# A change to a kernel

A Trainium2 kernel in Tile for eight cores. Each change is traced through the code before it is run; then its result is given, and at the end why.

## The inputs

From the reference program:

~~~python
D_MODEL = 1024
BATCH = 1
SEQ = 512
DEPTH = 1
N_META = 16
RET_HEADS = 4
RET_QK_DIM = D_MODEL // RET_HEADS
RET_WIDTH = 2 * D_MODEL
RET_V_DIM = RET_WIDTH // RET_HEADS
RET_CHUNK = 64
GLA_HEADS = 4
GLA_K_DIM = (D_MODEL // 2) // GLA_HEADS
GLA_WIDTH = D_MODEL
GLA_V_DIM = GLA_WIDTH // GLA_HEADS
GLA_GATE_RANK = 16
GLA_GATE_TAU = 16.0
GLA_CHUNK = 16
ROPE_BASE = 10000.0
EPS = 1e-6
IN_SIZES = (RET_HEADS * RET_QK_DIM, RET_HEADS * RET_QK_DIM, RET_WIDTH, RET_WIDTH,
            GLA_HEADS * GLA_K_DIM, GLA_HEADS * GLA_K_DIM, GLA_WIDTH, GLA_WIDTH,
            GLA_GATE_RANK, D_MODEL, D_MODEL)
IN_COLS = sum(IN_SIZES)
kernel_name = "hybrid_retention_gla_gated_merge"
_drawn_inputs = setup_float32
def setup_float32(seed: int = 0) -> dict:
    key = jax.random.key(0)
    ks = jax.random.split(key, 12)
    f = jnp.float32
    gk_dim = GLA_HEADS * GLA_K_DIM
    return {
        "x": jax.random.normal(ks[0], (BATCH, SEQ, D_MODEL), f),
        "meta_tokens": jax.random.normal(ks[1], (N_META, D_MODEL), f),
        "norm_gain": 1.0 + 0.02 * jax.random.normal(ks[2], (DEPTH, D_MODEL), f),
        "w_in": jax.random.normal(ks[3], (DEPTH, D_MODEL, IN_COLS), f) * D_MODEL ** -0.5,
        "w_gate_up": jax.random.normal(ks[4], (DEPTH, GLA_GATE_RANK, gk_dim), f) * GLA_GATE_RANK ** -0.5,
        "b_gate": 0.01 * jax.random.normal(ks[5], (DEPTH, gk_dim), f),
        "ret_norm_gain": 1.0 + 0.02 * jax.random.normal(ks[6], (DEPTH, RET_WIDTH), f),
        "gla_norm_gain": 1.0 + 0.02 * jax.random.normal(ks[7], (DEPTH, GLA_WIDTH), f),
        "w_branch_ret": jax.random.normal(ks[8], (DEPTH, RET_WIDTH, D_MODEL), f) * RET_WIDTH ** -0.5,
        "w_branch_gla": jax.random.normal(ks[9], (DEPTH, GLA_WIDTH, D_MODEL), f) * GLA_WIDTH ** -0.5,
        "w_out": jax.random.normal(ks[10], (DEPTH, D_MODEL, D_MODEL), f) * D_MODEL ** -0.5,
        "final_norm_gain": 1.0 + 0.02 * jax.random.normal(ks[11], (D_MODEL,), f),
    }
def setup_float32(seed=0):
    import zlib
    import numpy as np
    out = dict(_drawn_inputs(seed))
    spreads = {}
    factors = {'norm_gain': 3.193,
     'b_gate': 29.745,
     'ret_norm_gain': 31.427,
     'gla_norm_gain': 32.69,
     'final_norm_gain': 7.984}
    for name, (base, spread) in spreads.items():
        noise = np.random.default_rng([zlib.crc32(name.encode()), seed]).standard_normal(out[name].shape)
        drawn = base * np.exp(spread * noise) if base else spread * noise
        out[name] = __import__('jax').numpy.asarray(drawn.astype(out[name].dtype))
    for name, factor in factors.items():
        out[name] = (out[name] * factor).astype(out[name].dtype)
    return out
def setup_inputs():
    return {k: jnp.asarray(v).astype(jnp.bfloat16) for k, v in setup_float32(0).items()}
~~~

## The kernel

This version passes the check below. Parts that the changes do not touch are left out, as marked.

~~~python
import numpy as np
from concourse import bass, mybir
from concourse.libnrt import PhysicalAddress, TRN2_NUM_CORES_PER_NODE, get_dma_mask_from_physical, logical_to_physical_core_id
from concourse.kernels.custom_comms.operand import DstId, remote_transfer
BF = mybir.dt.bfloat16
F32 = mybir.dt.float32
ACT = mybir.ActivationFunctionType
ALU = mybir.AluOpType
EPS = 1e-6
GROUPS = [list(range(8))]
XR = 96
RW = 512 - XR
SW = 1024
GW = 256 + XR
def input_shard_spec():
    return {}
def rope_tables():
    half = 128
    inv = 10000.0 ** (-np.arange(half, dtype=np.float64) / half)
    pos = np.arange(528, dtype=np.float64)
    ang = inv[:, None] * pos[None, :]
    cs = np.stack([np.cos(ang), np.sin(ang)], axis=1).astype(np.float32)
    dec = np.zeros((4, 128, 10), np.float32)
    for h in range(4):
        lg = np.log1p(-(2.0 ** (-5.0 - h)))
        for t in range(5):
            p = 16.0 + 128 * t + np.arange(128) if t < 4 else np.arange(128) % 32 * 1.0
            dec[h, :, t] = np.exp((p - 264.0) * lg)
            dec[h, :, 5 + t] = np.exp((264.0 - p) * lg) / 16.0
    return cs, dec
def kernel(tc, ins, outs):
    with tc.manual_schedule():
        body(tc, ins, outs)
def body(tc, ins, outs):
    import ml_dtypes
    nc = tc.nc
    out = outs[0]
    x, w_in = ins["x"], ins["w_in"]
    cs_np, dec_np = rope_tables()
    cs_d = nc.inline_tensor(cs_np.astype(ml_dtypes.bfloat16), name="rope_cs")
    dec_d = nc.inline_tensor(dec_np, name="decay_c")
    tri = (np.arange(128)[:, None] <= np.arange(128)[None, :]).astype(np.uint8)
    tri_d = nc.inline_tensor(np.tile(tri, (1, 4)), name="tri_c")
    quad = (np.arange(128)[:, None] % 32 == np.arange(128)[None, :] % 32).astype(np.float32) / 1024.0
    quad_d = nc.inline_tensor(quad, name="quad_c")
    with tc.sbuf_pool(name="const", bufs=1) as const, tc.sbuf_pool(name="main", bufs=1) as main, \
            tc.sbuf_pool(name="w2", bufs=1) as w2p, tc.sbuf_pool(name="pre", bufs=1) as pre, \
            tc.sbuf_pool(name="s2", bufs=1) as S2, tc.sbuf_pool(name="ph1", bufs=2) as B, tc.psum_pool(name="p2a", bufs=1) as P2A:
        xt = main.tile([128, 5, 1024], BF, name="xt")
        gain8 = const.tile([8, 128], BF, name="gain8")
        quadm = const.tile([128, 128], F32, name="quadm")
        w1 = main.tile([128, 8, 512], BF, name="w1")
        def w_src(col, n, k0=0, k1=8):
            return w_in[0, 128 * k0:128 * k1, bass.ds(col, n)].rearrange("(k p) c -> p k c", p=128)
        warm = const.tile([128, 512], BF, name="warm")
        neghalf = const.tile([128, 5], F32, name="neghalf")
        ident = const.tile([128, 128], BF, name="ident")
        ones = const.tile([128, 1], F32, name="ones")
        ss = main.tile([128, 5], F32, name="ss")
        pa = P2A.tile([128, 512], F32, name="pa")
        def warmup(n, w=512, pa=pa):
            for _ in range(n):
                nc.tensor.matmul(pa[:, 0:w], warm[:, 0:128], warm[:, 0:w], start=True, stop=True)
        fr_w = const.tile([128, 1], F32, name="fr_w")
        nc.vector.memset(warm[:], 0.0)
        nc.vector.memset(neghalf[:], -0.5)
        nc.vector.memset(ones[:], 1.0)
        nc.vector.memset(ss[:], 1.0)
        nc.vector.memset(xt[0:32, 4, :], 0.0)
        nc.gpsimd.memset(ident[:], 1.0)
        nc.gpsimd.affine_select(ident[:], ident[:], pattern=[[1, 128]], compare_op=ALU.is_equal, fill=0.0, base=0, channel_multiplier=-1)
        warmup(17, 256)
        nc.sync.dma_start(out=xt[:, 0, :], in_=x[0, 0:128, :])
        nc.scalar.dma_start(out=xt[:, 1, :], in_=x[0, 128:256, :])
        nc.scalar.dma_start(out=gain8[:], in_=ins["norm_gain"][0, :].rearrange("(k p) -> k p", p=128))
        nc.scalar.activation(fr_w[:], neghalf[:, 0:1], ACT.Square)
        pid = nc.partition_id()
        col1 = nc.s_assert_within(pid * 512 + (pid // 4) * 5136 + 2048, 2048, 2048 + 7 * 512 + 5136)
        nc.sync.dma_start(out=w1[:, 0:4, :], in_=w_src(col1, 512, 0, 4))
        nc.sync.dma_start(out=w1[:, 4:8, :], in_=w_src(col1, 512, 4, 8))
        trim = const.tile([128, 128], BF, name="trim")
        gainT = const.tile([128, 8], F32, name="gainT")
        nc.scalar.dma_start(out=xt[:, 2, :], in_=x[0, 256:384, :])
        nc.scalar.dma_start(out=xt[:, 3, :], in_=x[0, 384:512, :])
        nc.scalar.dma_start(out=xt[0:16, 4, :], in_=ins["meta_tokens"][:, :])
        nc.scalar.dma_start(out=quadm[:], in_=quad_d[:, :])
        hg = pid % 4
        wlr = const.tile([128, 8, 16], BF, name="wlr")
        wup = const.tile([16, 128], BF, name="wup")
        bg16 = const.tile([128, 1], BF, name="bg16")
        nbg = const.tile([128, 1], F32, name="nbg")
        tri_t = const.tile([128, 4, 128], mybir.dt.uint8, name="tri_t")
        dec = const.tile([128, 10], F32, name="dec")
        hg = nc.s_assert_within(hg, 0, 3)
        KS = 5
        uTa = main.tile([128, KS, 512], BF, name="uTa")
        uTb = main.tile([128, 8 - KS, 512], BF, name="uTb")
        uMa = main.tile([128, KS, 32], BF, name="uMa")
        uMb = main.tile([128, 8 - KS, 32], BF, name="uMb")
        def U(k, c0=0, c1=512):
            return uTa[:, k, c0:c1] if k < KS else uTb[:, k - KS, c0:c1]
        def UM(k, n=32):
            return uMa[:, k, 0:n] if k < KS else uMb[:, k - KS, 0:n]
        stage = main.tile([128, 4, SW], BF, name="stage")
        recv = main.tile([64, 8, SW], BF, name="recv")
        allf = [main.tile([128, 8, 256], BF, name=f"allf{i}") for i in range(2)]
        flag = main.tile([128, 16], BF, name="flag")
        flags = main.tile([128, 8, 16], BF, name="flags")
        nc.gpsimd.memset(flag[:], 1.0)
        w2 = main.tile([128, 8, max(RW, GW)], BF, name="w2")
        v5 = main.tile([128, 5, 512], BF, name="v5")
        S5 = main.tile([128, 5, 512], BF, name="S5")
        G4 = xt[:, 0:4, 0:512]
        hgain = main.tile([128, 512], BF, name="hgain")
        wr = w2p.tile([128, 16, 1024], BF, name="wr")
        wg2 = w2p.tile([128, 8, 1024], BF, name="wg2")
        wo = w2p.tile([128, 8, 1024], BF, name="wo")
        xres = [main.tile([128, 256], BF, name=f"xres{i}") for i in range(2)]
        fgain = main.tile([128, 256], BF, name="fgain")
        R = main.tile([128, 5], F32, name="R")
        R2 = main.tile([128, 5], F32, name="R2")
        Rh = main.tile([128, 5], F32, name="Rh")
        Rs = main.tile([128, 4], F32, name="Rs")
        Rd = main.tile([128, 4], F32, name="Rd")
        nRd = main.tile([128, 1], F32, name="nRd")
        Rd2 = main.tile([128, 4], F32, name="Rd2")
        def xpose(P, t):
            n = 128 if t < 4 else 32
            if t < 4:
                pta = P.tile([128, KS, 128], BF, name="ps")
                ptb = P.tile([128, 8 - KS, 128], BF, name="ps") if t < 3 else P2A.tile([128, 8 - KS, 128], BF, name="pt3")
            else:
                pt = P2A.tile([128, 8, 32], BF, name="pt0")
                pta, ptb = pt[:, 0:KS, :], pt[:, KS:8, :]
            for k in range(8):
                nc.tensor.transpose((pta[:, k, 0:n] if k < KS else ptb[:, k - KS, 0:n]), xt[0:n, t, k * 128:k * 128 + 128], ident[0:n, 0:n])
            da, db = (uTa[:, :, 128 * t:128 * t + 128], uTb[:, :, 128 * t:128 * t + 128]) if t < 4 else (uMa[:], uMb[:])
            nc.vector.tensor_tensor(da, pta[:, 0:KS, 0:n], gainT[:, 0:KS].unsqueeze(2).to_broadcast([128, KS, n]), ALU.mult)
            for k in range(KS, 8):
                nc.scalar.mul(db[:, k - KS, :], ptb[:, k - KS, 0:n], gainT[:, k:k + 1])
        def sumsq(t):
            n = 128 if t < 4 else 32
            if t in (0, 2):
                sq = pre.tile([128, 1024], BF, name="sqd")
                nc.vector.tensor_tensor_reduce(sq[:n], xt[:n, t, :], xt[:n, t, :], 1.0 / 1024, 0.0, ALU.mult, ALU.add, ss[:n, t:t + 1])
            else:
                sq = pre.tile([128, 1024], BF, name="sqa")
                nc.scalar.activation(sq[:n], xt[:n, t, :], ACT.Square, scale=1.0 / 32, accum_out=ss[:n, t:t + 1])
        def rstd_a(a, b):
            nc.vector.tensor_scalar(R[:, a:b], ss[:, a:b], EPS, None, ALU.add)
            nc.gpsimd.tensor_tensor(R[:, a:b], R[:, a:b], neghalf[:, a:b], ALU.pow)
        def rstd_b(a, b):
            nc.vector.tensor_tensor(R2[:, a:b], R[:, a:b], R[:, a:b], ALU.mult)
        def load_k(dst, name, a, b):
            nc.sync.dma_start(out=dst[:, a:b, :], in_=ins[name][0, 128 * a:128 * b, :].rearrange("(k p) c -> p k c", p=128))
        def load_phase2():
            nc.sync.dma_start(out=fgain[:], in_=ins["final_norm_gain"][:].rearrange("(g f) -> g f", g=4).unsqueeze(1).to_broadcast([4, 32, 256]))
            for X in range(2):
                src = x[0, 256 * X:256 * X + 256, :].rearrange("(l c) (g f) -> c g l f", c=8, g=4)[bass.ds(pid, 1)]
                nc.sync.dma_start(out=xres[X][:], in_=src.rearrange("o g l f -> (o g) l f"))
            load_k(wg2, "w_branch_gla", 0, 4)
            load_k(wg2, "w_branch_gla", 4, 8)
            for q in range(3):
                load_k(wr, "w_branch_ret", 4 * q, 4 * q + 4)
            load_k(wr, "w_branch_ret", 12, 16)
        def load_wo(q):
            nc.sync.dma_start(out=wo[:, 2 * q:2 * q + 2, :], in_=ins["w_out"][0, 256 * q:256 * q + 256, :].rearrange("(k p) c -> p k c", p=128))
        def proj512(P, ts, w, mid=None):
            pss = [P.tile([128, 512], F32, name="ps") for t in ts]
            for hf in range(2):
                for i, (ps, t) in enumerate(zip(pss, ts)):
                    for k in range(4 * hf, 4 * hf + 4):
                        nc.tensor.matmul(ps[:], U(k, 128 * t, 128 * t + 128), w[:, k, :], start=k == 0, stop=k == 7, skip_group_check=True)
                if hf == 0 and mid is not None:
                    mid()
            return pss
        def proj_first(P, w, early):
            pss = [P.tile([128, 512], F32, name="ps") for t in range(2)]
            def half(t, hf):
                for k in range(4 * hf, 4 * hf + 4):
                    nc.tensor.matmul(pss[t][:], U(k, 128 * t, 128 * t + 128), w[:, k, :], start=k == 0, stop=k == 7, skip_group_check=True)
# ... lines 182 to 198 left out
        def ret_g(P, B, t):
            ps = P.tile([128, 512], F32, name="ps")
            for k in range(8):
                nc.tensor.matmul(ps[:, 0:RW], U(k, 128 * t, 128 * t + 128), w2[:, k, 0:RW], start=k == 0, stop=k == 7)
            sg = B.tile([128, RW], BF, name="sg")
            nc.scalar.activation(sg[:], ps[:, 0:RW], ACT.Silu, scale=R[:, t:t + 1])
            (nc.vector if t < 3 else nc.gpsimd).tensor_tensor(G4[:, t, 0:RW], sg[:], hgain[:, 0:RW], ALU.mult)
        def av_mm(P, t):
            ps = P.tile([128, 512], F32, name="ps") if t < 3 else P2A.tile([128, 512], F32, name="pt3")
            for J in range(t + 1):
                nc.tensor.matmul(ps[:], S5[:, J, 128 * t:128 * t + 128], v5[:, J, :], start=J == 0, stop=False)
            nc.tensor.matmul(ps[:], S5[:, 4, 128 * t:128 * t + 128], v5[:, 4, :], start=False, stop=True)
            return ps
        def av_stat(B, t, ps):
            st = B.tile([128, 6], F32, name="st")
            mv = B.tile([128, 2], F32, name="mv")
            rs = B.tile([128, 1], F32, name="rs")
            nc.vector.bn_stats(st[:], ps[:])
            nc.vector.bn_aggr(mv[:], st[:])
            nc.vector.tensor_scalar(rs[:], mv[:, 1:2], Rd2[:, t:t + 1], EPS, ALU.mult, ALU.add)
            nc.gpsimd.tensor_tensor(rs[:], rs[:], neghalf[:, 0:1], ALU.pow)
            return mv, rs
        def ret_av(P, B, t):
            ps = av_mm(P, t)
            mv, rs = av_stat(B, t, ps)
            av_out(B, t, ps, mv, rs)
        def av_out(B, t, ps, mv, rs):
            on = B.tile([128, 512], BF, name="on")
            nc.vector.scalar_tensor_tensor(on[:], ps[:], mv[:, 0:1], G4[:, t, :], ALU.subtract, ALU.mult)
            nc.vector.tensor_scalar(stage[:, t, 0:512], on[:], rs[:], Rd[:, t:t + 1], ALU.mult, ALU.mult)
        def ret_av01(P, B):
            ps0 = av_mm(P, 0)
            mv0, rs0 = av_stat(B, 0, ps0)
            nc.gpsimd.tensor_tensor(rs0[:], rs0[:], nRd[:], ALU.mult)
            tc0 = B.tile([128, 512], BF, name="on")
            nc.scalar.activation(tc0[:], ps0[:], ACT.Identity, scale=-1.0, bias=mv0[:, 0:1])
            ps1 = av_mm(P, 1)
            mv1, rs1 = av_stat(B, 1, ps1)
            nc.vector.tensor_tensor(tc0[:], tc0[:], G4[:, 0, :], ALU.mult)
            nc.scalar.mul(stage[:, 0, 0:512], tc0[:], rs0[:])
            av_out(B, 1, ps1, mv1, rs1)
        def gla_m(P, B, ts):
            for ps, t in zip(proj512(P, ts, w1), ts):
                gla_me(B, t, ps)
        def gla_me(B, t, ps):
            if True:
                tm = B.tile([128, 512], BF, name="tm")
                nc.scalar.activation(tm[:], ps[:], ACT.Tanh, scale=Rh[:, t:t + 1])
                nc.vector.tensor_scalar(stage[:, t, 512:1024], tm[:], 0.5, 0.5, ALU.mult, ALU.add)
        def gla_gp(P, t):
            ps = P.tile([128, 512], F32, name="ps")
            for k in range(8):
                nc.tensor.matmul(ps[:, 0:GW], U(k, 128 * t, 128 * t + 128), w2[:, k, 0:GW], start=k == 0, stop=k == 7)
            return ps
        def gla_ge(B, t, ps):
            sg = B.tile([128, 256], BF, name="sg")
            nc.scalar.activation(sg[:, 0:256], ps[:, 0:256], ACT.Silu, scale=R[:, t:t + 1])
            nc.vector.tensor_tensor(G4[:, t, 0:256], sg[:, 0:256], hgain[:, 0:256], ALU.mult)
            nc.scalar.activation(stage[:, t, 256:GW], ps[:, 256:GW], ACT.Silu, scale=R[:, t:t + 1])
        gvv = v5[:, :, 0:256]
        Sd = S5[:, 0, :].rearrange("p (a b) -> p a b", a=4)
        S256 = S5[:, 1, 0:256].rearrange("p (a b) -> p a b", a=2)
        S512 = S5[:, 2, :].rearrange("p (a b) -> p a b", a=2)
        Sm = S5[:, 3, :]
        def gla_av(P, B, t):
            terms = [(Sd[:, t, :], gvv[:, t, :])]
            if t % 2 == 1:
                terms.append((S256[:, t // 2, :], gvv[:, t - 1, :]))
            if t >= 2:
                for J in range(2):
                    terms.append((S512[:, J, 128 * (t - 2):128 * (t - 2) + 128], gvv[:, J, :]))
            terms.append((Sm[:, 128 * t:128 * t + 128], gvv[:, 4, :]))
            ps = P.tile([128, 512], F32, name="ps") if t < 3 else P2A.tile([128, 512], F32, name="pt3")
            for i, (a, b) in enumerate(terms):
                nc.tensor.matmul(ps[:, 0:256], a, b, start=i == 0, stop=i == len(terms) - 1)
            junk = B.tile([128, 256], BF, name="junk")
            so = B.tile([128, 1], F32, name="so")
            nc.scalar.activation(junk[:], ps[:, 0:256], ACT.Square, scale=Rs[:, t:t + 1], accum_out=so[:])
            og = B.tile([128, 256], BF, name="og")
            nc.vector.tensor_scalar(so[:], so[:], EPS, None, ALU.add)
            nc.gpsimd.tensor_tensor(so[:], so[:], neghalf[:, 0:1], ALU.pow)
            nc.vector.tensor_tensor(og[:], ps[:, 0:256], G4[:, t, 0:256], ALU.mult)
            nc.vector.tensor_scalar(stage[:, t, 0:256], og[:], so[:], R[:, t:t + 1], ALU.mult, ALU.mult)
        def meta_v(ps, w, n):
            for kk in range(2):
                for j in range(4):
                    nc.tensor.matmul(ps[32 * j:32 * j + 32, 0:n], UM(2 * j + kk), w[:, 2 * j + kk, 0:n],
                                     start=kk == 0, stop=kk == 1, skip_group_check=True)
        with tc.collective(replica_groups=GROUPS, shared_outs=[recv[:], allf[0][:], allf[1][:], flags[:]], sems=4) as cc:
            def a2a(t, c0, c1):
                cc.remote_dma_broadcast_einops(recv[16 * t:16 * t + 16, :, c0:c1], stage[:, t, c0:c1],
                                               remote_sem=cc.sems[t // 2], rearrange="R (r S) f -> S r R f")
            def a2a_early(t, n=512):
                a2a(t, 512, 512 + n)
            def a2a_late(t):
                a2a(t, 0, 512)
            def a2a_wait(X):
                cc.wait_inc(cc.sems[X], 64, acquire=[recv[32 * X:32 * X + 32]])
            def prologue(P, pa):
                pgn = P.tile([128, 8], BF, name="ps")
                nc.tensor.transpose(pgn[:], gain8[:], ident[0:8, 0:8])
                nc.vector.tensor_copy(gainT[:], pgn[:])
                xpose(P, 0)
                warmup(2, pa=pa)
                xpose(P, 1)
                warmup(2, pa=pa)
                sumsq(0)
                sumsq(1)
                nc.gpsimd.memset(trim[:], 1.0)
                nc.gpsimd.affine_select(trim[:], trim[:], pattern=[[1, 128]], compare_op=ALU.is_ge, fill=0.0, base=0, channel_multiplier=-1)
            fins = [S2.tile([128, 256], BF, name=f"fin{X}") for X in range(2)]
            def rxv(X):
                return recv[32 * X:32 * X + 32]
            def gate_mul(X, eng):
                rx = rxv(X)
                eng.tensor_tensor(rx[:, 0:4, RW:512], rx[:, 0:4, RW:512], rx[:, 4:8, 256:GW], ALU.mult)
            def phase2(P2):
                SRC = [(4 + j // 2, j % 2) for j in range(8)] + [(hh, b) for hh in range(4) for b in range(4)]
                WK = [("g", j) for j in range(8)] + [("r", k) for k in range(16)]
                gts = [S2.tile([128, 2, 256], BF, name=f"gt{X}") for X in range(2)]
                oTs = [S2.tile([128, 24, 32], BF, name=f"oT{X}") for X in range(2)]
                ptp = {(0, 8): (P2A, "pt0"), (8, 16): (P2A, "pa"), (16, 24): (P2, "pt2")}
                pbr = [P2.tile([128, 256], F32, name=f"pb{X}") for X in range(2)]
                pbg = {}
                epst = S2.tile([128, 1], F32, name="epst")
                dum2 = S2.tile([128, 1], F32, name="dum2")
                nc.gpsimd.memset(epst[:], EPS)
                def gate(X):
                    pg = P2.tile([128, 2, 256], F32, name="po")
                    idx = ident[32 * X:32 * X + 32, 32 * X:32 * X + 32]
                    for i in range(2):
                        for cg in range(4):
                            nc.tensor.matmul(pg[32 * cg:32 * cg + 32, i, :], idx, rxv(X)[:, 4 + cg // 2 + 2 * i, 512 + 256 * (cg % 2):768 + 256 * (cg % 2)],
                                             start=True, stop=True, skip_group_check=True)
                    nc.scalar.copy(gts[X][:], pg[:])
                def trans(X, a, b, eng):
                    idx = ident[32 * X:32 * X + 32, 32 * X:32 * X + 32]
                    pool, nm = ptp[(a, b)]
                    pt = pool.tile([128, b - a, 32], BF, name=nm)
                    for j in range(a, b):
                        s, blk = SRC[j]
                        nc.tensor.transpose(pt[:, j - a, :], rxv(X)[:, s, 128 * blk:128 * blk + 128], idx)
                    if eng is nc.scalar:
                        eng.copy(oTs[X][:, a:b, :], pt[:])
                    else:
                        eng.tensor_copy(oTs[X][:, a:b, :], pt[:])
                def branch(X, a, b):
                    if a == 0:
                        pbg[X] = P2.tile([128, 256], F32, name="pbg")
                    for j in range(a, b):
                        kind, k = WK[j]
                        w, dst = (wg2, pbg[X]) if kind == "g" else (wr, pbr[X])
                        first, last = j in (0, 8), j in (7, 23)
                        for cg in range(4):
                            nc.tensor.matmul(dst[32 * cg:32 * cg + 32, :], oTs[X][:, j, :], w[:, k, 256 * cg:256 * cg + 256],
                                             start=first, stop=last, skip_group_check=True)
                def merge_g(X):
                    mm = S2.tile([128, 2, 256], BF, name=f"mm{X}")
                    nc.vector.tensor_tensor(mm[:, 1, :], pbg[X][:], gts[X][:, 1, :], ALU.mult)
                    return mm
                def merge_mul(X, mm):
                    for q in range(2):
                        c = slice(128 * q, 128 * q + 128)
                        nc.vector.tensor_tensor(mm[:, 0, c], pbr[X][:, c], gts[X][:, 0, c], ALU.mult)
                def merge_t(X, mm):
                    mT = S2.tile([128, 2, 128], BF, name=f"mT{X}")
                    pt = [P2A.tile([128, 128], F32, name="pt3"), P2A.tile([128, 128], F32, name="pt0")]
                    for q in range(2):
                        for i in (1, 0):
                            nc.tensor.matmul(pt[q][:], mm[:, i, 128 * q:128 * q + 128], ident[:], start=i == 1, stop=i == 0, skip_group_check=True)
                    nc.scalar.copy(mT[:, 0, :], pt[0][:])
                    nc.vector.tensor_copy(mT[:, 1, :], pt[1][:])
                    return mT
                def resid(X):
                    po = P2.tile([128, 256], F32, name="po" if X == 0 else "pbg")
                    nc.tensor.matmul(po[:], ident[:], xres[X][:], start=True, stop=False, skip_group_check=True)
                    return po
                def merge_b(mT, po, ks):
                    for k in ks:
                        for cg in range(4):
                            nc.tensor.matmul(po[32 * cg:32 * cg + 32, :], mT[:, k % 2, 32 * (k // 2):32 * (k // 2) + 32], wo[:, k, 256 * cg:256 * cg + 256],
                                             start=False, stop=k == 7, skip_group_check=True)
                def merge_sq(X, po):
                    hh = S2.tile([128, 256], BF, name="hh")
                    fs = S2.tile([128, 1], F32, name=f"fs{X}")
                    nc.scalar.activation(hh[:], po[:], ACT.Square, accum_out=fs[:])
                    hg_ = S2.tile([128, 256], F32, name=f"hg{X}")
                    nc.vector.tensor_tensor(hg_[:], po[:], fgain[:], ALU.mult)
                    return fs, hg_
                def rnorm(X, fs):
                    pf = P2.tile([128, 1], F32, name="pt2")
                    nc.tensor.matmul(pf[:], quadm[:], fs[:], start=True, stop=True)
                    fr = S2.tile([128, 1], F32, name=f"fr{X}")
                    nc.scalar.activation(fr[:], pf[:], ACT.Sqrt, bias=epst[:])
                    return fr
                def final(X, hg_, fr):
                    nc.vector.reciprocal(fr[:], fr[:])
                    fin = fins[X]
                    nc.vector.tensor_scalar(fin[:], hg_[:], fr[:], None, ALU.mult)
# ... lines 398 to 428 left out
                merge_b(mT1, po1, (1, 3, 5, 7))
                fs1, hg1 = merge_sq(1, po1)
                fr1 = rnorm(1, fs1)
                final(1, hg1, fr1)
            def send():
                node = TRN2_NUM_CORES_PER_NODE
                for arm in tc.SwitchCoreId([mybir.EngineType.Pool], n=2 * node):
                    base = arm.logical - arm.logical % 8
                    ph = [logical_to_physical_core_id((base + r) % node, arm.node_id_4, trn_type="TRN2") for r in range(8)]
                    rank = arm.logical % 8
                    assert ph[rank] == arm.pa.phys
                    masks = [get_dma_mask_from_physical(p, ph[0]) for p in ph]
                    dst = PhysicalAddress.from_phys(ph[0])
                    inc = sum(bin(m).count("1") for m in masks)
                    def put(sem, src, to):
                        cc.remote_dma_fused([remote_transfer(
                            dst_ids=[DstId(rid=dst.rid, pnc=dst.pnc)], dma_engine_mask=masks[rank],
                            remote_sem=cc.sems[sem].sem, src=src, dst=to)])
                    put(2, flag[:], flags[:, rank, :])
                    for X in range(2):
                        put(2 + X, fins[X][:], allf[X][:, rank, :])
                    if rank == 0:
                        cc.wait_inc(cc.sems[2], 2 * inc, acquire=[allf[0][:], flags[:]])
                        cc.wait_inc(cc.sems[3], inc, acquire=[allf[1][:]])
            def store(X):
                with tc.If(pid == 0):
                    for g2 in range(2):
                        eng = nc.sync if g2 == 0 else nc.scalar
                        eng.dma_start(out=out[0, 256 * X:256 * X + 256, 512 * g2:512 * g2 + 512].rearrange("(l c) (g f) -> g l c f", c=8, g=2),
                                      in_=allf[X][64 * g2:64 * g2 + 64, :, :])
            with tc.If(pid < 4) as cmp:
                with tc.psum_pool(name="rP", bufs=5) as P:
                    h = nc.s_assert_within(pid, 0, 3)
                    with tc.sbuf_pool(name="ra", bufs=1) as A:
                        wk = A.tile([128, 8, 256], BF, name="wk")
                        nc.sync.dma_start(out=wk[:], in_=w_src(1024 + h * 256, 256))
                        wq = A.tile([128, 8, 256], BF, name="wq")
                        nc.sync.dma_start(out=wq[:], in_=w_src(h * 256, 256))
                        nc.sync.dma_start(out=dec[:], in_=dec_d[bass.ds(hg, 1), :, :].rearrange("o p a -> (o p) a"))
                        tk = A.tile([128, 2, 528], BF, name="tk")
                        nc.sync.dma_start(out=tk[:], in_=cs_d[:, :, :])
                        nc.sync.dma_start(out=w2[:, :, 0:256], in_=w_src(4096 + h * 512, 256))
                        nc.sync.dma_start(out=w2[:, :, 256:RW], in_=w_src(4096 + h * 512 + 256, RW - 256))
                        nc.sync.dma_start(out=hgain[:], in_=ins["ret_norm_gain"][0:1, bass.ds(h * 512, 512)].to_broadcast([128, 512]))
                        load_phase2()
                        pw = P2A.tile([128, 512], F32, name="pa")
                        prologue(P, pw)
                        kTm = A.tile([128, 2, 4, 32], BF, name="kTm")
                        nc.gpsimd.memset(kTm[:], 0.0)
                        vs = A.tile([128, 5], F32, name="vs")
                        pv = proj_first(P, w1, False)
                        rstd_b(0, 2)
                        nc.vector.tensor_tensor(vs[:, 0:2], R2[:, 0:2], dec[:, 5:7], ALU.mult)
                        nc.vector.tensor_scalar(v5[:, 0, :], pv[0][:], vs[:, 0:1], None, ALU.mult)
                        nc.scalar.mul(v5[:, 1, :], pv[1][:], vs[:, 1:2])
                        rstd_a(2, 5)
                        rstd_b(2, 5)
                        nc.vector.tensor_tensor(vs[:, 2:4], R2[:, 2:4], dec[:, 7:9], ALU.mult)
                        pv = proj512(P, (2, 3), w1)
                        nc.vector.tensor_scalar(v5[:, 2, :], pv[0][:], vs[:, 2:3], None, ALU.mult)
                        nc.scalar.mul(v5[:, 3, :], pv[1][:], vs[:, 3:4])
                        psm = P2A.tile([128, 512], F32, name="pt3")
                        meta_v(psm, w1, 512)
                        nc.vector.tensor_tensor(Rd[:], R[:, 0:4], dec[:, 0:4], ALU.mult)
                        nc.vector.tensor_tensor(Rd2[:], Rd[:], Rd[:], ALU.mult)
                        nc.vector.tensor_scalar(nRd[:], Rd[:, 0:1], -1.0, None, ALU.mult)
                        for t in range(4):
                            nc.gpsimd.tensor_copy(G4[:, t, RW:512], hgain[:, RW:512])
                        nc.gpsimd.memset(stage[:, :, 512:544], 0.0)
                        for t in range(4):
                            a2a_early(t, 32)
                        kT = A.tile([128, 2, 528], BF, name="kT")
                        qT = A.tile([128, 2, 512], BF, name="qT")
                        for (w, dst, tab, meta) in ((wk, kT, tk, True), (wq, qT, tk[:, :, 16:528], False)):
                            n = 528 if meta else 512
                            raw = A.tile([128, 2, 528], BF, name="raw%d" % meta)
                            for half in range(2):
                                if meta and half == 1:
                                    pm = P2A.tile([128, 32], F32, name="pa")
                                    nc.tensor.matmul(pm[:, 0:1], quadm[0:32, :], R2[0:32, 4:5], start=True, stop=True)
                                    nc.vector.tensor_scalar(vs[:, 4:5], pm[:, 0:1], 1024.0, dec[:, 9:10], ALU.mult, ALU.mult)
                                    nc.vector.tensor_scalar(v5[:, 4, :], psm[:], vs[:, 4:5], None, ALU.mult)
                                ps = P.tile([128, 512], F32, name="ps")
                                for k in range(8):
                                    nc.tensor.matmul(ps[:], w[:, k, half * 128:half * 128 + 128], U(k), start=k == 0, stop=k == 7)
                                nc.scalar.copy(raw[:, half, n - 512:n], ps[:])
                                if meta:
                                    pm = P2A.tile([128, 32], F32, name="pt0")
# ... lines 517 to 519 left out
                            mc = A.tile([128, 2, 528], BF, name="mc%d" % meta)
                            ms = A.tile([128, 2, 528], BF, name="ms%d" % meta)
# ... lines 522 to 529 left out
                        def scores(J):
                            n = 512 - 128 * J
                            ps = P.tile([128, 512], F32, name="ps")
                            for half in range(2):
                                nc.tensor.matmul(ps[:, 0:n], kT[:, half, 16 + 128 * J:144 + 128 * J], qT[:, half, 128 * J:512], start=half == 0, stop=half == 1)
                            nc.vector.tensor_tensor(S5[:, J, 128 * J:128 * J + 128], ps[:, 0:128], trim[:], ALU.mult)
                            if J < 3:
                                nc.scalar.copy(S5[:, J, 128 * J + 128:512], ps[:, 128:n])
                        ps = P.tile([128, 512], F32, name="ps")
                        for half in range(2):
                            nc.tensor.matmul(ps[:], kTm[:, half].rearrange("p a b -> p (a b)"), qT[:, half, :], start=half == 0, stop=half == 1)
                        nc.scalar.copy(S5[:, 4, :], ps[:])
                        scores(0)
                        scores(1)
                        scores(2)
                        ret_av01(P, B)
                        scores(3)
                        a2a_late(0)
                        a2a_late(1)
                        nc.gpsimd.memset(wo[0:1, 0, 0:1], 0.0)
                        load_wo(0)
                        ret_g(P, B, 2)
                        ret_av(P, B, 2)
                        a2a_late(2)
                        nc.gpsimd.memset(wo[0:1, 2, 0:1], 0.0)
                        load_wo(1)
                        ret_g(P, B, 3)
                with tc.psum_pool(name="rP2", bufs=1) as P2:
                    a2a_wait(0)
                    gate_mul(0, nc.vector)
                    ret_av(None, B, 3)
                    a2a_late(3)
                    nc.gpsimd.memset(wo[0:1, 4, 0:1], 0.0)
                    load_wo(2)
                    load_wo(3)
                    phase2(P2)
            with cmp.Else():
                with tc.psum_pool(name="gP", bufs=5) as P:
                    g = nc.s_assert_within(pid, 4, 7) - 4
                    with tc.sbuf_pool(name="ga", bufs=1) as A, tc.sbuf_pool(name="gb", bufs=2) as C:
                        nc.gpsimd.dma_start(out=tri_t[:], in_=tri_d[:, :].rearrange("p (a b) -> p a b", a=4))
                        nc.sync.dma_start(out=wlr[:], in_=w_in[0, :, 9216:9232].rearrange("(k p) c -> p k c", p=128))
                        wgk = A.tile([128, 8, 128], BF, name="wgk")
                        nc.sync.dma_start(out=wgk[:], in_=w_src(6656 + g * 128, 128))
                        nc.sync.dma_start(out=bg16[:], in_=ins["b_gate"][0:1, bass.ds(hg * 128, 128)].rearrange("o p -> p o"))
                        nc.sync.dma_start(out=wup[:], in_=ins["w_gate_up"][0, :, bass.ds(hg * 128, 128)])
                        wgq = A.tile([128, 8, 128], BF, name="wgq")
                        nc.sync.dma_start(out=wgq[:], in_=w_src(6144 + g * 128, 128))
                        wgv = A.tile([128, 8, 256], BF, name="wgv")
                        nc.sync.dma_start(out=wgv[:], in_=w_src(7168 + g * 256, 256))
                        nc.sync.dma_start(out=w2[:, :, 0:256], in_=w_src(8192 + g * 256, 256))
                        nc.sync.dma_start(out=w2[:, :, 256:GW], in_=w_src(4096 + RW + g * 512, XR))
                        nc.sync.dma_start(out=hgain[:, 0:256], in_=ins["gla_norm_gain"][0:1, bass.ds(g * 256, 256)].to_broadcast([128, 256]))
                        load_phase2()
                        pw = P2A.tile([128, 512], F32, name="pa")
                        prologue(P, pw)
                        kmr = A.tile([128, 4, 32], BF, name="kmr")
                        nc.gpsimd.memset(kmr[:], 0.0)
                        nc.gpsimd.memset(Sd, 0.0)
                        psS = pw[:].rearrange("p (a b) -> p a b", a=4)
                        pv = proj_first(P, w1, True)
                        nc.vector.tensor_scalar(Rh[:, 0:2], R[:, 0:2], 0.5, None, ALU.mult)
                        rstd_b(0, 5)
                        tms = []
                        for t in range(2):
                            tm = B.tile([128, 512], BF, name="tm")
                            nc.scalar.activation(tm[:], pv[t][:], ACT.Tanh, scale=Rh[:, t:t + 1])
                            tms.append(tm)
                        nc.vector.tensor_scalar(nbg[:], bg16[:], -1.0, None, ALU.mult)
                        nc.vector.tensor_scalar(Rh[:, 2:4], R[:, 2:4], 0.5, None, ALU.mult)
                        nc.vector.tensor_scalar(Rs[:], R[:, 0:4], 1.0 / 16, None, ALU.mult)
                        dumm = A.tile([128, 1], F32, name="dumm")
                        nc.scalar.activation(dumm[:], neghalf[:, 0:1], ACT.Softplus)
                        pl = P.tile([128, 5, 16], F32, name="ps")
                        for t in range(5):
                            for k in range(8):
                                lhs = U(k, 128 * t, 128 * t + 128) if t < 4 else UM(k)
                                n = 128 if t < 4 else 32
                                nc.tensor.matmul(pl[0:n, t, :], lhs, wlr[:, k, :], start=k == 0, stop=k == 7, skip_group_check=True)
                        gln = A.tile([128, 5, 16], BF, name="gln")
                        nc.vector.tensor_tensor(gln[:, 0:4, :], pl[:, 0:4, :], R[:, 0:4].unsqueeze(2).to_broadcast([128, 4, 16]), ALU.mult)
                        nc.vector.tensor_scalar(gln[0:32, 4, :], pl[0:32, 4, :], R[0:32, 4:5], None, ALU.mult)
                        gq = A.tile([128, 512], BF, name="gq")
                        gk = A.tile([128, 528], BF, name="gk")
                        pk = P.tile([128, 512], F32, name="ps")
                        for k in range(8):
                            nc.tensor.matmul(pk[:], wgk[:, k, :], U(k), start=k == 0, stop=k == 7)
                        pgl = P.tile([16, 544], BF, name="ps")
                        for t in range(4):
                            nc.tensor.transpose(pgl[:, 16 + 128 * t:144 + 128 * t], gln[:, t, :], ident[:])
                        nc.tensor.transpose(pgl[:, 0:16], gln[0:16, 4, :], ident[0:16, 0:16])
                        glrT = A.tile([16, 528], BF, name="glrT")
                        nc.vector.tensor_copy(glrT[:], pgl[:, 0:528])
                        pm = P2A.tile([128, 32], F32, name="pt0")
                        for k in range(8):
                            nc.tensor.matmul(pm[:, 0:16], wgk[:, k, :], UM(k, 16), start=k == 0, stop=k == 7)
                        nc.tensor.matmul(pm[:, 16:17], quadm[0:32, :], R2[0:32, 4:5], start=True, stop=True)
                        pq = P2A.tile([128, 512], F32, name="pt3")
                        for k in range(4):
                            nc.tensor.matmul(pq[:], wgq[:, k, :], U(k), start=k == 0, stop=False, skip_group_check=True)
                        R2m = A.tile([128, 1], F32, name="R2m")
# ... lines 631 to 638 left out
                        sp = A.tile([128, 528], F32, name="sp")
                        psz = P.tile([128, 512], F32, name="ps")
                        nc.tensor.matmul(psz[:], wup[:], glrT[:, 16:528], start=True, stop=True)
                        pm = P2A.tile([128, 32], F32, name="pt0")
# ... lines 643 to 649 left out
                        cum = A.tile([128, 528], F32, name="cum")
                        nc.vector.tensor_tensor_scan(cum[:], ones[:].to_broadcast([128, 528]), sp[:], 0.0, ALU.mult, ALU.add)
                        pc = A.tile([128, 2, 4], F32, name="pc")
                        cx = cum[:, 16:528]
                        gkx = gk[:, 16:528]
                        ql = {L: A.tile([128, 512], BF, name=f"ql{L}") for L in (32, 64, 128, 256, 512)}
                        kl = {L: A.tile([128, 512], BF, name=f"kl{L}") for L in (32, 64, 128, 256, 512)}
                        qm = A.tile([128, 512], BF, name="qm")
                        km = A.tile([128, 16], BF, name="km")
                        def level_sub(L, full):
                            nb_ = 512 // L
                            d = C.tile([128, 512], F32, name="d")
# ... lines 662 to 665 left out
                            e = C.tile([128, 512], BF, name="e")
                            f = C.tile([128, 512], BF, name="f")
# ... lines 668 to 673 left out
                            def mults():
                                nc.vector.tensor_tensor(v3(ql[L][:])[:, :, qs], v3(e[:])[:, :, qs], v3(gq[:])[:, :, qs], ALU.mult)
                                nc.vector.tensor_tensor(v3(kl[L][:])[:, :, ks], v3(f[:])[:, :, ks], v3(gkx)[:, :, ks], ALU.mult)
                            return mults
                        def level_big():
# ... lines 679 to 682 left out
                            e5 = A.tile([128, 512], BF, name="e5")
                            e2 = A.tile([128, 512], BF, name="e2")
                            em = A.tile([128, 528], BF, name="em")
# ... lines 686 to 693 left out
                            def mults():
                                v2 = lambda a: a.rearrange("p (n r) -> p n r", r=256)
                                nc.vector.tensor_tensor(v2(ql[256][:])[:, :, 128:256], v2(e2[:])[:, :, 128:256], v2(gq[:])[:, :, 128:256], ALU.mult)
                                nc.vector.tensor_tensor(v2(kl[256][:])[:, :, 0:128], v2(e2[:])[:, :, 0:128], v2(gkx)[:, :, 0:128], ALU.mult)
                                nc.vector.tensor_tensor(qm[:], em[:, 16:528], gq[:], ALU.mult)
                                nc.vector.tensor_tensor(km[:], em[:, 0:16], gk[:, 0:16], ALU.mult)
                                nc.vector.tensor_copy(kmr[:, :, 0:16], km[:].unsqueeze(1).to_broadcast([128, 4, 16]))
                                nc.vector.tensor_tensor(ql[512][:, 256:512], e5[:, 256:512], gq[:, 256:512], ALU.mult)
                                nc.vector.tensor_tensor(kl[512][:, 0:256], e5[:, 0:256], gkx[:, 0:256], ALU.mult)
                            return mults
                        def gvproj(t, ev):
                            ps = P.tile([128, 512], F32, name="ps")
                            if t < 4:
                                for k in range(8):
                                    nc.tensor.matmul(ps[:, 0:256], U(k, 128 * t, 128 * t + 128), wgv[:, k, :], start=k == 0, stop=k == 7)
                            else:
                                meta_v(ps, wgv, 256)
                            sc = R2[:, t:t + 1] if t < 4 else R2m[:]
                            if ev == 0:
                                nc.vector.tensor_scalar(gvv[:, t, :], ps[:, 0:256], sc, None, ALU.mult)
                            else:
                                nc.scalar.mul(gvv[:, t, :], ps[:, 0:256], sc)
                        gvproj(0, 1)
                        m32 = level_sub(32, True)
                        gvproj(1, 0)
                        m64 = level_sub(64, False)
                        gvproj(2, 0)
                        m32()
                        gvproj(3, 0)
                        m128 = level_sub(128, False)
                        gvproj(4, 0)
                        m64()
                        for t in range(4):
                            for b in range(4):
                                c = 128 * t + 32 * b
                                nc.tensor.matmul(psS[32 * b:32 * b + 32, t, 32 * b:32 * b + 32], kl[32][:, c:c + 32], ql[32][:, c:c + 32], start=True, stop=True, skip_group_check=True)
                        mbig = level_big()
                        m128()
                        pg = [gla_gp(P, 0), gla_gp(P, 1)]
                        for L in (64, 128):
                            hf = L // 2
                            for t in range(4):
                                for b in range(128 // L):
                                    c = 128 * t + L * b
                                    nc.tensor.matmul(psS[L * b:L * b + hf, t, L * b + hf:L * b + L], kl[L][:, c:c + hf], ql[L][:, c + hf:c + L], start=True, stop=True, skip_group_check=True)
                        mbig()
                        nc.vector.copy_predicated(Sd, tri_t[:], psS)
                        nc.scalar.activation(dumm[:], neghalf[:, 0:1], ACT.Silu)
                        gla_ge(B, 0, pg[0])
                        gla_ge(B, 1, pg[1])
                        pm2 = proj512(P, (2,), w1)
                        gla_me(B, 2, pm2[0])
                        ps = P2A.tile([128, 512], F32, name="pt3")
                        nc.tensor.matmul(ps[:], kmr[:].rearrange("p a b -> p (a b)"), qm[:], start=True, stop=True)
                        nc.vector.tensor_copy(Sm, ps[:])
                        ps = P.tile([128, 512], F32, name="ps")
                        for m in range(2):
                            nc.tensor.matmul(ps[:, 256 * m:256 * m + 256], kl[512][:, 128 * m:128 * m + 128], ql[512][:, 256:512], start=True, stop=True, skip_group_check=True)
                        nc.scalar.copy(S5[:, 2, :], ps[:])
                        ps = P2A.tile([128, 256], F32, name="pt0")
                        for m in range(2):
                            nc.tensor.matmul(ps[:, 128 * m:128 * m + 128], kl[256][:, 256 * m:256 * m + 128], ql[256][:, 256 * m + 128:256 * m + 256], start=True, stop=True, skip_group_check=True)
                        nc.vector.tensor_copy(S5[:, 1, 0:256], ps[:, 0:256])
                        pm3 = proj512(P, (3,), w1)
                        gla_av(P, B, 0)
                        gla_av(P, B, 1)
                        a2a_late(0)
                        a2a_late(1)
                        nc.gpsimd.memset(wo[0:1, 0, 0:1], 0.0)
                        load_wo(0)
                        gla_me(B, 3, pm3[0])
                        a2a_early(2)
                        a2a_early(3)
                        gla_ge(B, 2, gla_gp(P, 2))
                        gla_av(P, B, 2)
                        a2a_late(2)
                        nc.gpsimd.memset(wo[0:1, 2, 0:1], 0.0)
                        load_wo(1)
                        gla_ge(B, 3, gla_gp(P, 3))
                with tc.psum_pool(name="gP2", bufs=1) as P2:
                    a2a_wait(0)
                    gate_mul(0, nc.vector)
                    gla_av(None, B, 3)
                    a2a_late(3)
                    nc.gpsimd.memset(wo[0:1, 4, 0:1], 0.0)
                    load_wo(2)
                    load_wo(3)
                    phase2(P2)
            send()
            store(0)
            store(1)
~~~

## The check

Each version is built for the chip and then run in the instruction-level simulator with its race detector on. The run must end, and the outputs must be finite and agree with the reference within bounds. A version can fail by a data race, a semaphore race, a deadlock, NaN or inf, wrong values, a read of memory that it has not written, or a refusal by the build. The simulator fills memory that was never written with NaN and refuses most reads of bytes that still belong to an earlier tile. Tile gives a tile its slot at its first write; tiles of one tag take their slots in the order in which the code first writes them, while other ready work may be reordered; a deadlock over slots is found when the kernel is built.

## Change 1, to the kernel above

~~~diff
--- before.py
+++ after.py
@@ -8,7 +8,7 @@
 ALU = mybir.AluOpType
 EPS = 1e-6
 GROUPS = [list(range(8))]
-XR = 96
+XR = 144
 RW = 512 - XR
 SW = 1024
 GW = 256 + XR
@@ -83,7 +83,6 @@
         nc.scalar.dma_start(out=xt[:, 2, :], in_=x[0, 256:384, :])
         nc.scalar.dma_start(out=xt[:, 3, :], in_=x[0, 384:512, :])
         nc.scalar.dma_start(out=xt[0:16, 4, :], in_=ins["meta_tokens"][:, :])
-        nc.scalar.dma_start(out=quadm[:], in_=quad_d[:, :])
         hg = pid % 4
         wlr = const.tile([128, 8, 16], BF, name="wlr")
         wup = const.tile([16, 128], BF, name="wup")
@@ -294,14 +293,14 @@
                 a2a(t, 0, 512)
             def a2a_wait(X):
                 cc.wait_inc(cc.sems[X], 64, acquire=[recv[32 * X:32 * X + 32]])
-            def prologue(P, pa):
+            def prologue(P, pa, nw):
                 pgn = P.tile([128, 8], BF, name="ps")
                 nc.tensor.transpose(pgn[:], gain8[:], ident[0:8, 0:8])
                 nc.vector.tensor_copy(gainT[:], pgn[:])
                 xpose(P, 0)
-                warmup(2, pa=pa)
+                warmup(nw, pa=pa)
                 xpose(P, 1)
-                warmup(2, pa=pa)
+                warmup(nw, pa=pa)
                 sumsq(0)
                 sumsq(1)
                 nc.gpsimd.memset(trim[:], 1.0)
@@ -465,6 +464,7 @@
                         wq = A.tile([128, 8, 256], BF, name="wq")
                         nc.sync.dma_start(out=wq[:], in_=w_src(h * 256, 256))
                         nc.sync.dma_start(out=dec[:], in_=dec_d[bass.ds(hg, 1), :, :].rearrange("o p a -> (o p) a"))
+                        nc.sync.dma_start(out=quadm[:], in_=quad_d[:, :])
                         tk = A.tile([128, 2, 528], BF, name="tk")
                         nc.sync.dma_start(out=tk[:], in_=cs_d[:, :, :])
                         nc.sync.dma_start(out=w2[:, :, 0:256], in_=w_src(4096 + h * 512, 256))
@@ -472,7 +472,7 @@
                         nc.sync.dma_start(out=hgain[:], in_=ins["ret_norm_gain"][0:1, bass.ds(h * 512, 512)].to_broadcast([128, 512]))
                         load_phase2()
                         pw = P2A.tile([128, 512], F32, name="pa")
-                        prologue(P, pw)
+                        prologue(P, pw, 2)
                         kTm = A.tile([128, 2, 4, 32], BF, name="kTm")
                         nc.gpsimd.memset(kTm[:], 0.0)
                         vs = A.tile([128, 5], F32, name="vs")
@@ -575,6 +575,7 @@
                         nc.sync.dma_start(out=wup[:], in_=ins["w_gate_up"][0, :, bass.ds(hg * 128, 128)])
                         wgq = A.tile([128, 8, 128], BF, name="wgq")
                         nc.sync.dma_start(out=wgq[:], in_=w_src(6144 + g * 128, 128))
+                        nc.sync.dma_start(out=quadm[:], in_=quad_d[:, :])
                         wgv = A.tile([128, 8, 256], BF, name="wgv")
                         nc.sync.dma_start(out=wgv[:], in_=w_src(7168 + g * 256, 256))
                         nc.sync.dma_start(out=w2[:, :, 0:256], in_=w_src(8192 + g * 256, 256))
@@ -582,7 +583,7 @@
                         nc.sync.dma_start(out=hgain[:, 0:256], in_=ins["gla_norm_gain"][0:1, bass.ds(g * 256, 256)].to_broadcast([128, 256]))
                         load_phase2()
                         pw = P2A.tile([128, 512], F32, name="pa")
-                        prologue(P, pw)
+                        prologue(P, pw, 0)
                         kmr = A.tile([128, 4, 32], BF, name="kmr")
                         nc.gpsimd.memset(kmr[:], 0.0)
                         nc.gpsimd.memset(Sd, 0.0)
@@ -742,7 +743,6 @@
                         gla_ge(B, 0, pg[0])
                         gla_ge(B, 1, pg[1])
                         pm2 = proj512(P, (2,), w1)
-                        gla_me(B, 2, pm2[0])
                         ps = P2A.tile([128, 512], F32, name="pt3")
                         nc.tensor.matmul(ps[:], kmr[:].rearrange("p a b -> p (a b)"), qm[:], start=True, stop=True)
                         nc.vector.tensor_copy(Sm, ps[:])
@@ -754,6 +754,7 @@
                         for m in range(2):
                             nc.tensor.matmul(ps[:, 128 * m:128 * m + 128], kl[256][:, 256 * m:256 * m + 128], ql[256][:, 256 * m + 128:256 * m + 256], start=True, stop=True, skip_group_check=True)
                         nc.vector.tensor_copy(S5[:, 1, 0:256], ps[:, 0:256])
+                        gla_me(B, 2, pm2[0])
                         pm3 = proj512(P, (3,), w1)
                         gla_av(P, B, 0)
                         gla_av(P, B, 1)
~~~

### Trace

1. The hunks in order.
 - `XR = 144` (was 96). RW goes from 416 to 368 and GW from 352 to 400. This touches `w2`, `sg`, `G4`, `stage`, `recv` columns, `hgain` and two weight loads.
 - The `quadm` load on the scalar queue before the branch is removed.
 - `prologue` takes `nw`, the number of warm-up matmuls into its `pa` argument, issued twice. This touches PSUM tag "pa".
 - Ret branch: `quadm` is loaded on sync after `dec`, and `prologue(P, pw, 2)` is called.
 - GLA branch: `quadm` is loaded on sync after `wgq`, and `prologue(P, pw, 0)` is called.
 - `gla_me(B, 2, pm2[0])` moves from just after `pm2` to after the `S5[:, 1, 0:256]` copy. This touches tag "ps" of `gP`, tag "tm" and `stage[:, 2, 512:1024]`.

2. XR, weights. Do the split columns still meet? The ret core loads `w2[:, :, 0:256]`, then `w2[:, :, 256:RW]` with RW - 256 = 112 columns from 4096 + 512h + 256, so it covers head columns 0 to 367. The GLA core loads `w2[:, :, 256:GW]`, 144 columns from 4096 + 368 + 512g, so it covers 368 to 511. For g = 3 the last column is 4096 + 368 + 1536 + 143 = 6143, inside the retention gate block, which ends at 6144. `w2` is `max(RW, GW)` = 400 wide (was 416), so both loads fit and the tile shrinks.

3. XR, compute. `ret_g` writes `ps[:, 0:368]` and `G4[:, t, 0:368]`, while the gpsimd copies fill `G4[:, t, 368:512]` from `hgain[:, 368:512]`. `av_out` reads all 512 columns, so the two ranges must meet without a gap, and 368 is both the end and the start. In GLA, `gla_gp` writes `ps[:, 0:400]` within one 512-column bank, and `gla_ge` writes `stage[:, t, 256:400]`. `gate_mul` multiplies `rx[:, 0:4, 368:512]` (144 columns) by `rx[:, 4:8, 256:400]` (144 columns). The shapes agree and the pairing of columns is the one from step 2.

4. Columns 400 to 511 of the GLA `stage` are sent by `a2a(t, 0, 512)`. Does anyone use the received copy? `SRC` takes blocks 0 and 1 from sources 4 to 7, that is columns 0 to 255, and `gate_mul` stops at GW. The span shrinks from 160 to 112 columns and no printed consumer reads it. The number of transfers does not depend on XR, so the `wait_inc` of 64 keeps its meaning.

5. `quadm`. Who writes it before each reader? Ret readers: `quadm[0:32, :]` in the meta part of the rotary loop, and `rnorm`. Both follow the sync load in the same arm. GLA readers: `pm[:, 16:17]` and `rnorm`, after the load that follows `wgq`. `send` and `store` do not read it. The operand is f32 to f32, DRAM to SBUF, on a plain HWDGE queue, so no cast is involved, and Tile derives the wait on the DMA's semaphore. The tile lives in `const`, still open in both arms; `hgain` is likewise first written separately in each arm. No reader precedes its write.

6. `gla_me(B, 2, ...)` later. Does `pm2[0]` hold a slot that a later tile needs? Tag "ps" in `gP` has five slots. From `pg[0]` on, the order is pg0, pg1, pm2, the `kl[512]` product, pm3: five tiles. pg0 and pg1 are read by `gla_ge` before pm2. The next two tiles, in `gla_av(0)` and `gla_av(1)`, take pg0's and pg1's slots. The tile of `gla_gp(P, 2)` is the fifth after pm2, and in the order of the code `gla_me(2)` reads pm2 before it. On the scalar queue the tanh now sits behind the copy to `S5[:, 2, :]`, which waits only for a matmul already issued. `a2a_early(2)` is still after the write of `stage[:, 2, 512:1024]`. No cycle and no missing write here.

7. `prologue(P, pw, 0)`. `warmup(nw, pa=pa)` loops `for _ in range(n)`, so with 0 it emits nothing, twice. In ret it is still 2. What did these matmuls write in GLA? `nc.tensor.matmul(pa[:, 0:w], warm[:, 0:128], warm[:, 0:w], start=True, stop=True)` with w = 512 and `warm` memset to 0.0 fills all 128 partitions and 512 columns of `pw` with zeros. Is `pw` only scratch in GLA? No: `psS = pw[:].rearrange("p (a b) -> p a b", a=4)` makes it the score accumulator.

8. What writes `psS` after the change? Take t = 0; the other t are alike.
 - L = 32: b = 0..3 writes rows 32b to 32b+31, columns 32b to 32b+31, the four diagonal blocks.
 - L = 64, hf = 32: b = 0 writes rows 0-31, columns 32-63; b = 1 writes rows 64-95, columns 96-127.
 - L = 128, hf = 64: b = 0 writes rows 0-63, columns 64-127.
 Of sixteen 32×32 blocks, 4 + 2 + 4 = 10 are written. The six blocks below the diagonal, for instance rows 32-63 with columns 0-31 and rows 96-127 with columns 0-95, receive nothing. That holds for t = 3, columns 384-511 of the bank, as well.

9. Who reads them? `nc.vector.copy_predicated(Sd, tri_t[:], psS)` takes the whole [128, 4, 128] operand. The mask `tri` is 0 for row > column, so the six blocks are never selected into `Sd`, which is memset to 0. Would values therefore be right? Yes, selection leaves zeros there. But the instruction still streams the source operand; the mask chooses what is written, not which bytes the access pattern reads.

10. What do those bytes hold? The first tile of tag "pa" was written by `warmup(17, 256)`, columns 0 to 255 only. `P2A` has `bufs=1`, so `pw` takes the same slot, now at its first write, which is the L = 32 matmul. In columns 0-255 (t = 0, 1) the unwritten blocks still carry the earlier tile's bytes. In columns 256-511 (t = 2, 3) no printed line has written the bank in this arm.

11. Can a start flag cover them? The Trainium skill's PSUM page states that `first_mm` clears bits, not data, over the bank and the quadrants, and that bytes not written keep their old data. So the matmuls of step 8 give the lower blocks no value. Could unseen lines? `proj_first` is handed `P`, not `pw`, and `warmup`'s default `pa` is the outer tile. Parts of the GLA body, `level_sub` and `level_big` are left out; no printed line fills `psS`.

12. Weighing. XR, `quadm` and the moved `gla_me` close in steps 2 to 6. The removed GLA warm-up was also the zero fill of `psS`; without it, `copy_predicated` reads 6 of 16 blocks per t that `pw` never wrote, on every schedule and on all four GLA cores. The masked values would not reach the output, so wrong values are not the expected form, and NaN would be confined to unselected elements. The forecast is a refused read of unwritten or earlier-tile PSUM bytes at that instruction. The remaining doubt is whether an unselected source element counts as read.

Verdict before the run: it reads memory that it has not written, or goes out of bounds (chance of passing: 17 in 100).

### Result

The version read memory that it had not written, or went out of bounds.

~~~text
concourse.bass_interp.WorkerFailure: Worker process crashed during simulation: 5 (exit code 1), 6 (exit code 1), 7 (exit code 1), 8 (exit code 1)
Worker 5 raised RuntimeError: Attempt to read data for psum tensor pa_1068 (id: 58) accessed memory that's potentially conflicting with
- pa_126 (line 60, id: 1)
(The other workers' errors are in this exception's `raised`, and on stderr.)
~~~

## Trying a fix

Step 10 found it: `pa_1068` is the GLA arm's `pw`, read through `psS` by `copy_predicated`; `pa_126` is the earlier "pa" tile. Four workers, 5 to 8, match four GLA cores. A repair must write all 512 columns before the score matmuls; a memset keeps `nw` at 0.

~~~diff
--- before.py
+++ after.py
@@ -589,4 +589,5 @@
                         nc.gpsimd.memset(Sd, 0.0)
                         psS = pw[:].rearrange("p (a b) -> p a b", a=4)
+                        nc.vector.memset(pw[:], 0.0)
                         pv = proj_first(P, w1, True)
                         nc.vector.tensor_scalar(Rh[:, 0:2], R[:, 0:2], 0.5, None, ALU.mult)
~~~

The memset becomes the first write of `pw` and covers all 128 partitions and 512 columns. The score matmuls come later, each with `start=True`, which clears bits but keeps the zeros elsewhere. VectorE may write f32 PSUM. It waits for the outer warm-up matmuls, which wait for nothing in this arm, so no slot cycle arises. The remaining risk is a second fault hidden behind the read, in the `XR` or `gla_me` hunks; their steps closed. Chance of passing: 90 in 100.

The patched version passed the check.

The run confirms that filling `pw` on VectorE removes the refused read; the patched version was not run on a chip. The memset gives every byte of `pw` a value, so the read rule is met; by the printed code it changes no element that `tri_t` selects. It gives up no part of the change. The try says a repair "must write all 512 columns"; only the six unwritten blocks per t needed values, so the full memset is wider than needed. The other hunks passed only together.

## Why change 1 failed

By the check's description, most reads of bytes that still belong to an earlier tile are refused, and the runs bear out that the simulator counts the whole source operand of `copy_predicated` as read, whatever the mask selects. The message names the tile and not the instruction; `copy_predicated` is the only printed reader of `psS`. Before the change, the zero matmuls of `warmup(2, pa=pa)` gave every byte of `pw` a value.

On a chip the failing version would probably give right values: the mask `tri` is 0 in those blocks and `Sd` is memset to 0, so the stale bytes are not selected. By the code only the checker objects; no chip run shows it (not run).

The trace in hindsight. The forecast was right. Steps 7 to 9 decided it, and step 10 gave the form of the message. Recounted, they hold, as do RW = 368, GW = 400 and last column 6143 in steps 1 to 3, and the slot count in step 6. The failing run and the pass of the patched version settle step 12's doubt: in the simulator an unselected source element counts as read.

To carry over. When a warm-up or dummy matmul is removed, check whether its target tile is later used as an operand that real writes fill only partly; in this check a masked read such as `copy_predicated` still needs every source byte written under that tile.
